# A change to a kernel

A Trainium2 kernel in raw Bass. Each change is traced through the code before it is run; then its result is given, and at the end why.

## The inputs

From the reference program:

~~~python
D_MODEL = 2048
BATCH = 1
SEQ = 512
DEPTH = 1
D_MIX = D_MODEL
NSA_HEADS = 8
NSA_KV_HEADS = 2
NSA_GROUP = NSA_HEADS // NSA_KV_HEADS
NSA_HEAD_DIM = 128
NSA_WIDTH = NSA_HEADS * NSA_HEAD_DIM
NSA_KV_WIDTH = NSA_KV_HEADS * NSA_HEAD_DIM
CMP_BLOCK = 32
CMP_STRIDE = 16
SLC_BLOCK = 64
SLC_TOP_N = 16
WINDOW = 512
SLC_QBLK = 64
WIN_QBLK = 128
RWKV_WIDTH = D_MIX - NSA_WIDTH
RWKV_HEAD_DIM = 64
RWKV_HEADS = RWKV_WIDTH // RWKV_HEAD_DIM
DECAY_LORA = 64
AAA_LORA = 64
SHIFT_COLS = 3 * RWKV_WIDTH + DECAY_LORA + AAA_LORA
NUM_BUCKETS = 32
MAX_DISTANCE = 1024
NORM_EPS = 1e-6
RWKV_GN_EPS = 64e-5
COL_Q = NSA_WIDTH
COL_KV = 6 * NSA_KV_WIDTH
COL_GATE = 3 * NSA_HEADS
COL_ZA = NSA_WIDTH
COL_ZB = RWKV_WIDTH
IN_COLS = COL_Q + COL_KV + COL_GATE + COL_ZA + SHIFT_COLS + COL_ZB
DEPTH_2 = 2
CHUNK = 64
Q_BLOCK = 128
N_MIXERS = 2
EPS = 1e-6
A_HEADS = 16
A_NOPE = 128
A_ROPE = 64
A_QK = A_NOPE + A_ROPE
A_V = 128
A_Q_LORA = 512
A_KV_LORA = 512
A_WIDTH = A_HEADS * A_V
def setup_inputs(seed=0):
    out = dict(first_inputs(seed))
    for name, value in second_inputs(seed + 1).items():
        if name != "x":
            out[name + "_2"] = value
    return out
def setup_inputs(seed=0):
    import zlib
    import numpy as np
    out = dict(_drawn_inputs(seed))
    spreads = {}
    factors = {'cmp_pos_k': 8.0,
     'rwkv_ln_b': 3.672,
     'a_norm_2': 8.0,
     'a_q_norm_2': 8.0,
     'a_kv_norm_2': 8.0,
     'a_q_gain_2': 8.0,
     'a_k_gain_2': 8.0,
     'b_norm_2': 4.89,
     'b_q_gain_2': 8.0,
     'b_k_gain_2': 8.0,
     'b_lambda_q2_2': 36.07,
     'b_lambda_k2_2': 9.693,
     'b_subln_2': 178.058,
     'b_lambda_q1_2': 2.824,
     'b_lambda_k1_2': 5.071}
    for name, (base, spread) in spreads.items():
        noise = np.random.default_rng([zlib.crc32(name.encode()), seed]).standard_normal(out[name].shape)
        drawn = base * np.exp(spread * noise) if base else spread * noise
        out[name] = __import__('jax').numpy.asarray(drawn.astype(out[name].dtype))
    for name, factor in factors.items():
        out[name] = (out[name] * factor).astype(out[name].dtype)
    return out
~~~

## The kernel

This version passes the check below. Parts that the changes do not touch are left out, as marked.

~~~python
from contextlib import ExitStack, contextmanager
import numpy as np
import concourse.bass as bass
from concourse import mybir
F32 = mybir.dt.float32
F32R = mybir.dt.float32r
I32 = mybir.dt.int32
ALU = mybir.AluOpType
ACT = mybir.ActivationFunctionType
AX = mybir.AxisListType.X
P = 128
T = 512
# ... lines 13 to 21 left out
RW = 1024
NPAIR = RW // P
# ... lines 24 to 118 left out
class Kernel:
    def __init__(self, nc, ctx, dram):
# ... lines 121 to 125 left out
        self.XH = self.sb("XH", [P, KT, T], F32R)
        at.append(aligned(nc))
        self.XL = self.sb("XL", [P, KT, T], F32R)
# ... lines 129 to 132 left out
        self.C = self.sb("C", [P, nconst])
# ... lines 134 to 138 left out
        self.PSB = [ctx.enter_context(nc.psum_tensor(f"PS{i}", [P, T], F32)) for i in range(8)]
        self.PROJ = nc.dram_tensor("proj_scratch", [NPROJ, P, T], F32).ap()
        self.RESD = nc.dram_tensor("residual_scratch", [KT, P, T], F32).ap()
        self.MIXD = [nc.dram_tensor(f"mixed_scratch_{x}", [KT, P, T], F32).ap() for x in ("hi", "lo")]
# ... lines 143 to 159 left out
    def sb(self, name, shape, dt=F32):
        return self.ctx.enter_context(self.nc.sbuf_tensor(name, shape, dt))
    def sem(self, name):
        if self.scoped is None:
            return self.ctx.enter_context(self.nc.semaphore(name))
        self.scoped.append(self.nc.alloc_semaphore(name=name))
        return self.scoped[-1]
# ... lines 167 to 176 left out
    def prm(self, name, i=0):
        return self.PRM[:, bass.ds(i + PC[name], 1)]
# ... lines 179 to 187 left out
def f32(ap):
    return ap.bitcast(F32)
# ... lines 190 to 213 left out
def start(k, st, res_out):
    nc, d, B, C = k.nc, k.d, k.PSB, k.c
# ... lines 216 to 241 left out
    def low(engine, c, done):
        engine.tensor_tensor(k.XL[:, c, :], TM[c % 4], f32(k.XH[:, c, :]), ALU.subtract).then_inc(done, 1)
    with nc.Block() as block:
# ... lines 245 to 271 left out
        def _(pe):
# ... lines 273 to 279 left out
                        last = nc.tensor.transpose(TURN[g][:, c * P:(c + 1) * P], X[:, b, (4 * g + c) * P:(4 * g + c + 1) * P], C("ident"))
                    last.then_inc(turned, 1)
            pe.wait_ge(g_in, 16)
            nc.tensor.transpose(ROWB[:, 0:NG1], rows[0:NG1, 0, :], C("ident")[0:NG1, 0:NG1]).then_inc(g_t, 1)
# ... lines 284 to 295 left out
                last = nc.tensor.transpose(TURN[0][:, b * P:(b + 1) * P], rows[:, b, :], C("ident"))
# ... lines 297 to 299 left out
        def _(act):
# ... lines 301 to 306 left out
            def to_high(c):
                act.wait_ge(scaled, c + 1)
                A(k.XH[:, c, :], TM[c % 4], ACT.Copy).then_inc(high, 1)
# ... lines 310 to 328 left out
        def _(dve):
            V = nc.vector
            def factor(b):
# ... lines 332 to 334 left out
                V.tensor_scalar(DG[:, b, :], C("ident"), R4[:, b:b + 1], None, ALU.mult).then_inc(diag, 1)
            def scale(c):
# ... lines 337 to 341 left out
                V.scalar_tensor_tensor(out=TM[c % 4], in0=k.RES[:, c, :], scalar=k.prm("pre_g", c), in1=RSB[:, :], op0=ALU.mult, op1=ALU.mult).then_inc(scaled, 1)
# ... lines 343 to 376 left out
        self.by = {}
# ... lines 378 to 413 left out
    def matmuls(self, pe, n, bank, xh, xl, k0, start, stop, part=None):
# ... lines 415 to 507 left out
def nsa(k, st, tiles, ntile, res_out):
    nc, d = k.nc, k.d
    B, C = k.PSB, k.c
    room = Room(k, 8 * T)
    E = room.tiles(NH)
# ... lines 513 to 521 left out
    Z, EV, S = room.tiles(2), room.tiles(2), room.tiles(3)
# ... lines 523 to 540 left out
    h_mm, c_c, s_s, hb, o_mm, o_c = (k.sem("cmp_" + x) for x in ("hidden", "const", "sigmoid", "silu", "out", "copied"))
# ... lines 542 to 544 left out
    s_out, s_xh, s_xl, o_spill = (k.sem("nsa_" + x) for x in ("out", "hi", "lo", "spilled"))
    evac_d, a_sig, pair_in = k.sem("nsa_evacuated"), k.sem("nsa_sigmoid"), k.sem("nsa_pair_in")
# ... lines 547 to 565 left out
    with nc.Block() as block:
        @block.sync
        def _(sp):
# ... lines 569 to 584 left out
            def store(t):
                sp.wait_ge(evac_d, t + 1)
                j = features.index(t) % 2
                sp.dma_start(k.PROJ[tiles[t][1], :, :], EV[:, j, :]).then_inc(ev_out[j], 16)
            def spill(h):
                sp.wait_ge(s_xl, h + 1)
                for x in range(2):
                    sp.dma_start(k.MIXD[x][h, :, :], HL[:, x, :]).then_inc(o_spill, 16)
# ... lines 593 to 633 left out
            sp.wait_ge(o_spill, 32 * NH)
# ... lines 635 to 643 left out
        def _(pe):
            mm = nc.tensor.matmul
            def unit(u):
                t = u // 2
                if u % 2 == 0 and t >= 2:
                    pe.wait_ge(evac_d, t - 1)
# ... lines 650 to 661 left out
            def hidden(n):
                pe.wait_ge(w1_in, 32 * n + 32)
                pe.wait_ge(pos_c, n + 1)
                pe.wait_ge(evac_d, 2 * n + 2)
                if n:
                    pe.wait_ge(hb, 1)
# ... lines 668 to 670 left out
            def compressed(n):
                pe.wait_ge(hb, n + 1)
# ... lines 673 to 681 left out
            def turned_values(n):
                pe.wait_ge(evac_d, (where[VS0], where[VS0 + 1], where[VW0], where[VW0 + 1], where[G0])[n] + 1)
# ... lines 684 to 690 left out
                    last = nc.tensor.transpose(B[2 + n % 2][:, tb * P:tb * P + rows], src[0:rows, tb * P:(tb + 1) * P], C("ident")[0:rows, 0:rows])
                last.then_inc(v_t, 1)
            def scores(n):
# ... lines 694 to 700 left out
                if n % NI == 0:
                    pe.wait_ge(evac_d, where[Q0 + h] + 1)
# ... lines 703 to 711 left out
                    last = nc.tensor.transpose(B[2 + n % 2][0:w, kb * P:(kb + 1) * P], S[:, n % 3, kb * P:kb * P + w], C("ident"))
# ... lines 713 to 751 left out
        def _(act):
            A = nc.scalar.activation
            def silu(n):
                act.wait_ge(c_c, n + 1)
                if n:
                    act.wait_ge(hb, 1)
                A(SIGM, B[4][:, 0:NG], ACT.Sigmoid, bias=CST).then_inc(s_s, 1)
            def sigmoid(t):
# ... lines 760 to 762 left out
                if kind == "gates":
                    A(TM[0:NGATE, :], bank[0:NGATE, :], ACT.Sigmoid).then_inc(a_sig, 1)
# ... lines 765 to 768 left out
                A(Z[:, h % 2, :], bank[:, :], ACT.Sigmoid).then_inc(a_sig, 1)
# ... lines 770 to 783 left out
            def high(h):
                act.wait_ge(s_out, h + 1)
                if h:
                    act.wait_ge(o_spill, 32 * h)
# ... lines 788 to 817 left out
        def _(dve):
            V = nc.vector
            TTn, STT, TS = V.tensor_tensor, V.scalar_tensor_tensor, V.tensor_scalar
            def evac(t):
# ... lines 822 to 847 left out
                else:
                    dve.wait_ge(a_sig, sigmoids.index(t) + 1)
                    if kind == "gates":
                        V.tensor_copy(TM[0:NGATE, :], TM[0:NGATE, :]).then_inc(evac_d, 1)
                    else:
                        z = Z[:, (c - ZA0) % 2, :]
                        TTn(z, bank, z, ALU.mult).then_inc(evac_d, 1)
                    return
                V.tensor_copy(out, bank).then_inc(evac_d, 1)
# ... lines 857 to 863 left out
            def hidden(n):
# ... lines 865 to 872 left out
                STT(out=HB, in0=B[4][:, 0:NG], scalar=CST, in1=SIGM, op0=ALU.add, op1=ALU.mult).then_inc(hb, 1)
# ... lines 874 to 887 left out
            def bias(n):
# ... lines 889 to 898 left out
                STT(out=S[:, j, 0:w], in0=B[n % 2][:, 0:w], scalar=SCALE, in1=bb, op0=ALU.mult, op1=ALU.add).then_inc(s_b, 1)
# ... lines 900 to 914 left out
            def output(h):
                dve.wait_ge(s_pv, 3 * h + 3)
                dve.wait_ge(evac_d, where[ZA0 + h] + 1)
# ... lines 918 to 954 left out
class Marks:
    def __init__(self, k, tag, **order):
        self.order = {e: {n: j + 1 for j, n in enumerate(names)} for e, names in order.items()}
        self.sem = {e: k.sem(f"{tag}_{e}") for e in order}
        self.n = {e: len(names) for e, names in order.items()}
        self.next = dict.fromkeys(order, 0)
    def wait(self, eng, i, *steps):
        for s in steps if i >= 0 else ():
            e, name = s.split(".")
            eng.wait_ge(self.sem[e], i * self.n[e] + self.order[e][name])
    def did(self, instruction, e, name):
        assert self.order[e][name] == self.next[e] % self.n[e] + 1, (e, name, self.next[e] % self.n[e])
        self.next[e] += 1
        instruction.then_inc(self.sem[e], 1)
def rwkv(k, st, tiles, first, OU):
# ... lines 970 to 978 left out
    AR = k.STG
# ... lines 980 to 990 left out
    SQ = take(T)
    VB = SQ
# ... lines 993 to 998 left out
    OMK = take(NPAIR)
    QT, Y = take(T), take(T)
    EV = room.tiles(2)
    NL = len(LEVELS)
    C, B = k.c, k.PSB
# ... lines 1004 to 1007 left out
    N = Marks(k, "rwkvp",
              pe=["zw", "za", "ss", "rk", "tV", "tB", "tK", "tA", "bs"],
              act=["sgw", "sqk", "sga", "root", "rb", "ew", "ewi", "ewp", "am", "tokV", "tokB", "tokK", "tokA"],
              dve=["z0", "dr", "mr", "dk", "mk", "dv", "mv", "nmax", "nrec", "scan", "lp", "kn", "ba", "bt", "kp", "kt", "at", "rt", "bo", "wc", "bon"])
    G = Marks(k, "rwkvg", pe=["g0", "g1", "g2", "g3", "lm"], dve=["gb0", "gb1", "gb2", "gb3", "t0a", "tt0a", "t0b"])
    S = Marks(k, "rwkvs",
              pool=[f"lot{l}" for l in levels],
              pe=[f"{x}{h}{l}" for l in levels[:-1] for x in "xt" for h in halves] + ["uv"] + [f"{x}{h}{NL - 1}" for x in "xt" for h in halves] + ["pt0", "pt1", "gt0", "h0", "gt1", "h1", "q", "y"] + [f"s{c}" for c in range(1, NCH - 1)] + ["yf"],
              act=[f"xc{h}{l}" for l in levels for h in halves] + ["uvc", "ptc0", "ptc1"],
              dve=[f"ta{h}{l}" for l in levels for h in halves] + ["gti", "hb", "qt"] + [f"su{c}" for c in range(1, NCH - 1)])
    E = Marks(k, "rwkvy", pe=["cen", "var", "vt"], act=["yy", "sqy", "yc", "vsqrt", "vb", "xh"], dve=["ve", "vrec", "yn", "yb", "yz", "xl"])
    w_m, w_t, col_zero = k.sem("rwkv_lora_mixed"), k.sem("rwkv_lora_tanh"), k.sem("rwkv_col_zero")
    ld, z_in = k.sem("rwkv_in"), k.sem("rwkv_z_in")
    s_store = [k.sem(f"rwkv_stored{j}") for j in range(2)]
    evac_d, a_sig, o_spill, x_back, xa_back = (k.sem("rwkv_" + x) for x in ("evacuated", "sigmoid", "spilled", "x_back", "xa_back"))
    FBK = 4
    KEPT = 3
    NT = [2, 2, 2, 2, 2, 2, 1, 0]
    PRE = 4
    NU = 2 * len(tiles)
    W0 = NU
    OUTB = out_banks(k)
# ... lines 1030 to 1035 stand in the diff
        return first + PRE + sum(NT[:i]) + j if j < NT[i] else None
    def stored(eng, t):
        m = t - first
        eng.wait_ge(s_store[m % 2], 16 * (m // 2) + 16)
    def blk(b):
        return slice(b * P, (b + 1) * P)
# ... lines 1042 to 1049 left out
    with nc.Block() as block:
        @block.sync
        def _(sp):
            def load(i):
# ... lines 1054 to 1057 left out
                for n, c0 in enumerate((R0, K0, V0)):
                    sp.dma_start(IN[:, n, 1:T + 1], k.PROJ[c0 + i, :, :]).then_inc(ld, 16)
                for e, w in ((0, "rwkv_w2"), (1, "rwkv_a2")):
                    sp.dma_start(W2[rows(e), :], d[w][0, :, i * P:(i + 1) * P]).then_inc(ld, 16)
            def gate(i):
                E.wait(sp, i - 1, "dve.xl")
                if 1 <= i <= NPAIR - KEPT:
# ... lines 1065 to 1070 stand in the diff
                sp.dma_start(k.PROJ[tiles[t][1], :, :], EV[:, m, :]).then_inc(s_store[m], 16)
            def spill(i):
                E.wait(sp, i, "dve.xl")
                for x, buf in enumerate((SQ, Z)):
                    sp.dma_start(k.MIXD[x][NPAIR + i, :, :], buf).then_inc(o_spill, 16)
# ... lines 1076 to 1080 left out
            for i in range(NPAIR):
                if i + 1 < NPAIR:
                    load(i + 1)
                for j in range(4):
# ... lines 1085 to 1088 left out
                    if j == 1 and 2 <= i < NPAIR - KEPT + 2:
                        spill(i - 2)
                    if j == 2 and tile(i, 0) is not None:
                        store(tile(i, 0))
                    if j == 3 and i:
                        gate(i - 1)
# ... lines 1095 to 1108 stand in the diff
        @block.gpsimd
        def _(pool):
            for i in range(NPAIR):
                for l in levels:
                    if l == 1:
                        G.wait(pool, i, "dve.gb3")
                        S.wait(pool, i - 1, f"pe.x1{NL - 1}")
                    elif l > 2:
# ... lines 1117 to 1119 left out
        def _(pe):
# ... lines 1121 to 1132 left out
            def piece(i, j):
                u = unit(i, j // 2)
                if u is None:
                    return
                t = u // 2
                if u % 2 == 0 and j % 2 == 0 and t > first:
                    pe.wait_ge(evac_d, t - first)
# ... lines 1140 to 1151 stand in the diff
                if j % 2 == 0 and j:
                    pe.wait_ge(evac_d, j // 2)
                st.matmuls(pe, u, B[FBK], k.XHT, k.XLT, 8 * (u % 2), u % 2 == 0, u % 2 == 1)
            def decays(i, e):
                if e == 0:
# ... lines 1157 to 1160 left out
                    N.wait(pe, i - 1, "act.tokA")
# ... lines 1162 to 1164 left out
            def key_sums(i):
# ... lines 1166 to 1168 left out
                for b in range(TB):
                    last = mm(B[6 if i else 5][:, 2 * b:2 * b + 2], SQN[:, blk(b)], C("cmask"), start=True, stop=True)
                N.did(last, "pe", "ss")
            def key_roots(i):
                N.wait(pe, i, "act.rb")
                S.wait(pe, i - 1, "act.uvc")
                for b in range(TB):
                    last = nc.tensor.transpose(B[7][:, blk(b)], RB[:, blk(b)], C("ident"))
# ... lines 1177 to 1182 left out
            def bs_turned(i):
                E.wait(pe, i - 2, "dve.yn")
# ... lines 1185 to 1192 left out
            def gram(i, g):
                if g < 2:
                    S.wait(pe, i - 1, ("dve.gti", "dve.hb")[g])
# ... lines 1196 to 1202 left out
            def lower(i):
                S.wait(pe, i - 1, "dve.qt")
                G.did(each(range(NCH), lambda c, e: mm(B[0][rows(e), tok(c)], AR[rows(e), 0, tok(c)], SQN[rows(e), tok(c)], start=True, stop=True)), "pe", "lm")
            def products(i, l):
                for h in halves:
                    S.wait(pe, i, f"pool.lot{l}")
                    if l == 1:
                        G.wait(pe, i, "dve.t0b")
                        S.wait(pe, i - 1, "dve.qt", f"dve.su{NCH - 2}")
# ... lines 1212 to 1228 left out
            def solved(i):
                S.wait(pe, i, "act.uvc")
                N.wait(pe, i, "act.tokA")
                for h in halves:
                    S.wait(pe, i, f"dve.ta{h}{NL - 1}")
                    S.did(each(range(HC), lambda c, e: mm(B[h][rows(e), blk(c)], TT[rows(e), h, 1, c, :], TOK[rows(e), 0:2, HC * h + c, :], start=True, stop=True)), "pe", f"pt{h}")
# ... lines 1235 to 1254 left out
            def state(i, c):
                S.wait(pe, i, "dve.hb" if c == 1 else f"dve.su{c - 1}")
                prev = HB[:, 0, :] if c == 1 else ST[:, c, :]
                S.did(each((c,), lambda c, e: mm(B[1][rows(e), 0:CH], GTI[rows(e), c, :], prev[rows(e), :], start=True, stop=True)), "pe", f"s{c}")
            def from_state(i):
                S.wait(pe, i, "dve.qt", f"dve.su{NCH - 2}")
# ... lines 1261 to 1263 left out
                S.did(each(range(1, NCH), one), "pe", "yf")
            def centred(i):
                E.wait(pe, i, "act.yy")
                if i + 1 < NPAIR:
# ... lines 1268 to 1273 stand in the diff
                for b in range(TB):
                    last = mm(B[5][:, 2 * b:2 * b + 2], SQ[:, blk(b)], C("cmask"), start=True, stop=True)
                E.did(last, "pe", "var")
            def out_roots(i):
# ... lines 1278 to 1286 stand in the diff
            ahead(2)
            decays(0, 1)
            key_sums(0)
            ahead(3)
            key_roots(0)
# ... lines 1292 to 1299 left out
                gram(0, g)
            lower(0)
            ahead(6)
            ahead(7)
            for i in range(NPAIR):
# ... lines 1305 to 1316 stand in the diff
                    if l == 1 and tail:
                        centred(i - 1)
                    if l in (2, 3) and more:
                        decays(i + 1, l - 2)
                    if l == 3 and tail:
# ... lines 1322 to 1344 left out
                    ks_turned(i + 1)
                    as_turned(i + 1)
                from_state(i)
                if more:
                    bonus_sums(i + 1)
# ... lines 1350 to 1362 stand in the diff
        def _(act):
            A = nc.scalar.activation
            act.wait_ge(w_m, 2)
            A(TW[0:64, :], TW[0:64, :], ACT.Tanh).then_inc(w_t, 1)
            def gates(i, e):
                if e == 0:
# ... lines 1369 to 1371 left out
                    N.did(A(LW, B[6][:, :], ACT.Sigmoid, bias=k.prm("w0", i)), "act", "sgw")
                else:
                    N.wait(act, i, "pe.za")
                    N.did(A(AS, B[6][:, :], ACT.Sigmoid, bias=k.prm("a0", i)), "act", "sga")
# ... lines 1376 to 1378 left out
            def sigmoid(t):
# ... lines 1380 to 1385 left out
                A(EV[:, m % 2, :], B[FBK][:, :], ACT.Sigmoid).then_inc(a_sig, 1)
            def squares(i):
# ... lines 1388 to 1390 left out
                N.did(A(SQN, M[:, 1, :], ACT.Square, scale=k.prm("k_k", i)), "act", "sqk")
# ... lines 1392 to 1399 left out
            def exps(i):
# ... lines 1401 to 1405 left out
                N.did(A(L, AS, ACT.Identity, scale=k.prm("k_a", i), bias=OMK[:, i:i + 1]), "act", "am")
# ... lines 1407 to 1410 left out
            def out_copy(i):
                S.wait(act, i, "pe.yf")
                E.wait(act, i - 1, "act.xh", "dve.xl")
                E.did(A(Y, B[5][:, :], ACT.Copy), "act", "yy")
            def out_squares(i):
                E.wait(act, i, "pe.cen")
                E.wait(act, i - 1, "pe.vt")
                if 1 <= i <= NPAIR - KEPT:
                    act.wait_ge(o_spill, 32 * i)
                E.did(A(SQ, B[7][:, :], ACT.Square), "act", "sqy")
                E.did(A(Y, B[7][:, :], ACT.Copy), "act", "yc")
# ... lines 1422 to 1424 left out
            def out_spread(i):
                E.wait(act, i, "dve.vrec", "pe.var")
                E.did(A(VB.rearrange("p (b e f) -> p b e f", b=TB, e=2), wide(RQ[:, 2, :, :]), ACT.Copy), "act", "vb")
            def high(i):
                E.wait(act, i, "dve.yz")
                if i < NPAIR - KEPT:
                    E.wait(act, i, "pe.vt")
                    x = r32(SQ)
                else:
                    act.wait_ge(st.s_used, NU)
                    x = k.XH[:, i + NPAIR, :]
                E.did(A(x, Y, ACT.Copy), "act", "xh")
# ... lines 1437 to 1457 left out
            for i in range(NPAIR):
# ... lines 1459 to 1481 left out
                S.wait(act, i - 1, "pe.pt1")
# ... lines 1483 to 1514 left out
        def _(dve):
            V = nc.vector
            TTn, STT, TS = V.tensor_tensor, V.scalar_tensor_tensor, V.tensor_scalar
# ... lines 1518 to 1521 left out
            STT(out=TW, in0=M[:, 0, :], scalar=k.prm("mu", 24), in1=WA[:, 1:T + 1], op0=ALU.mult, op1=ALU.add).then_inc(w_m, 1)
            TS(OMK, k.PRM[:, PC["k_a"]:PC["k_a"] + NPAIR], -1.0, 1.0, ALU.mult, ALU.add).then_inc(w_m, 1)
# ... lines 1524 to 1528 left out
            def mixed(i, n):
# ... lines 1530 to 1540 left out
                N.did(STT(out=M[:, n, :], in0=DT, scalar=k.prm("mu", i + mu), in1=IN[:, n, 1:T + 1], op0=ALU.mult, op1=ALU.add), "dve", "m" + x)
# ... lines 1542 to 1552 left out
            def unit_keys(i):
                N.wait(dve, i, "pe.rk")
                N.did(STT(out=KK, in0=M[:, 1, :], scalar=k.prm("k_k", i), in1=B[7][:, :], op0=ALU.mult, op1=ALU.mult), "dve", "kn")
# ... lines 1556 to 1566 left out
            def removals(i):
# ... lines 1568 to 1570 left out
                N.did(STT(out=AR[:, 0, :], in0=KK, scalar=-1.0, in1=EWP, op0=ALU.mult, op1=ALU.mult), "dve", "at")
            def queries(i):
                S.wait(dve, i - 1, "dve.qt")
                G.wait(dve, i - 1, "pe.g3")
                N.did(TTn(AR[:, 1, :], M[:, 0, :], EW, ALU.mult), "dve", "rt")
            def bonus(i):
                N.wait(dve, i, "dve.at")
                N.did(STT(out=EWP, in0=M[:, 0, :], scalar=k.prm("r_k", i), in1=M[:, 1, :], op0=ALU.mult, op1=ALU.mult), "dve", "bo")
# ... lines 1579 to 1583 left out
            def gram(i):
# ... lines 1585 to 1591 left out
                S.wait(dve, i - 1, "pe.pt1")
# ... lines 1593 to 1608 left out
            def state_inputs(i):
                S.wait(dve, i, "pe.gt1")
                S.did(TTn(GTI, B[2][:, :].rearrange("p (c f) -> p c f", f=CH), eye(NCH), ALU.add), "dve", "gti")
# ... lines 1612 to 1614 left out
                S.did(TTn(HB, B[3][:, :].rearrange("p (c f) -> p c f", f=CH), WC2[i % 2].unsqueeze(2).broadcast_to([P, NCH, CH]), ALU.mult), "dve", "hb")
                S.wait(dve, i, "pe.q")
                S.did(TTn(QT, B[0][:, :], AR[:, 1, :], ALU.add), "dve", "qt")
            def state(i, c):
                S.wait(dve, i, f"pe.s{c}")
                if c == 1:
                    S.wait(dve, i, "dve.hb")
                S.did(STT(out=ST[:, c + 1, :], in0=B[1][:, 0:CH], scalar=WC2[i % 2][:, c:c + 1], in1=HB[:, c, :], op0=ALU.mult, op1=ALU.add), "dve", f"su{c}")
            def out_means(i):
                E.wait(dve, i, "pe.var")
                E.did(TS(RQ[:, 2, :, :], B[5][:, 0:2 * TB].rearrange("p (b e) -> p b e", e=2), 1.0 / 64, GN_EPS, ALU.mult, ALU.add), "dve", "ve")
            def out_recip(i):
                E.wait(dve, i, "act.vsqrt")
# ... lines 1628 to 1634 stand in the diff
            def out_gated(i):
                E.wait(dve, i, "dve.yb")
                dve.wait_ge(z_in, i * 16 + 16)
                E.did(TTn(Y, Y, Z, ALU.mult), "dve", "yz")
            def low(i):
                E.wait(dve, i, "act.xh")
                hi, lo = (SQ, r32(Z)) if i < NPAIR - KEPT else (f32(k.XH[:, i + NPAIR, :]), k.XL[:, i + NPAIR, :])
                E.did(TTn(lo, Y, hi, ALU.subtract), "dve", "xl")
# ... lines 1643 to 1645 left out
            def evac(t):
# ... lines 1647 to 1651 left out
                if tiles[t][0] == "zb":
                    dve.wait_ge(a_sig, sigmoids.index(t) + 1)
                    TTn(ev, bank, ev, ALU.mult).then_inc(evac_d, 1)
                else:
                    if m >= 2:
                        dve.wait_ge(s_store[m % 2], 16 * (m // 2))
                    V.tensor_copy(ev, bank).then_inc(evac_d, 1)
# ... lines 1659 to 1688 left out
            for i in range(NPAIR):
                more, tail = i + 1 < NPAIR, i > 0
# ... lines 1691 to 1744 left out
            i = NPAIR - 1
# ... lines 1746 to 1753 left out
class Angles:
# ... lines 1755 to 1804 left out
        self.step(dve, V.tensor_scalar(KF, ANG, -float(np.pi), TWO_PI, ALU.is_lt, ALU.mult))
        self.step(dve, V.tensor_tensor(ANG, ANG, KF, ALU.add))
        self.step(dve, V.tensor_scalar(out, ANG, 3.1415925, -3.1415925, ALU.min, ALU.max))
    def sines(self, act):
        act.wait_ge(self.s_step, 10 + 2 * 12 + 1)
# ... lines 1810 to 1816 stand in the diff
def mixed_out(k, st, OU, angles):
    nc = k.nc
    Y = k.AR[:, 8 * T:24 * T].rearrange("p (c t) -> p c t", t=T)
    SQ, ACC = k.STG, k.AR[:, 30 * T:31 * T]
    OUTB = out_banks(k)
    W0 = OU[0, 0]
    EPSC, RT4 = k.AR[:, ARENA - 8:ARENA - 7], k.AR[:, ARENA - TB:ARENA]
    SUM, RSB = k.PSB[1], k.PSB[4]
    m_evac, m_sq, m_acc, x_in, m_eps, m_sum, m_root, m_rec, m_diag = (k.sem("mix_" + x) for x in (
        "evacuated", "square", "added", "res_in", "eps", "summed", "root", "recip", "diagonal"))
# ... lines 1827 to 1829 left out
    with nc.Block() as block:
# ... lines 1831 to 1838 left out
        def _(pe):
# ... lines 1840 to 1845 left out
            for j, x in enumerate((ACC, SQ[:, 1, :])):
# ... lines 1847 to 1857 left out
        def _(act):
            for n in range(KT):
# ... lines 1860 to 1864 left out
                nc.scalar.activation(SQ[:, n % 2, :], Y[:, n, :], ACT.Square).then_inc(m_sq, 1)
# ... lines 1866 to 1883 left out
        def _(dve):
            nc.vector.memset(EPSC, EPS).then_inc(m_eps, 1)
            for n in range(KT):
# ... lines 1887 to 1889 left out
                nc.vector.tensor_copy(Y[:, n, :], OUTB[n % 4][:, :]).then_inc(m_evac, 1)
# ... lines 1891 to 1906 left out
            nc.vector.tensor_tensor(SQ[:, 0, :].rearrange("p (b t) -> p b t", t=P), k.c("ident").unsqueeze(1).broadcast_to([P, TB, P]), RT4.unsqueeze(2).broadcast_to([P, TB, P]), ALU.mult).then_inc(m_diag, 1)
# ... lines 1908 to 1941 left out
def latent(k, st, units, res_out):
    nc, d = k.nc, k.d
    B, C = k.PSB, k.c
# ... lines 1945 to 1956 left out
    QRG, KR, SQ, SWS = tiles(2), tiles(2), tiles(3), take(T)
# ... lines 1958 to 1969 left out
    Y = k.AR[:, 8 * T:24 * T].rearrange("p (c t) -> p c t", t=T)
# ... lines 1971 to 1974 left out
    SQO, ACC = k.STG, KPR
# ... lines 1976 to 1982 left out
    N = Marks(k, "mlap",
              pe=["k0", "k1", "kn", "rk0", "rk1", "qr", "qn0", "sw", "qn1", "qrs", "qns"],
              act=["sk0", "sk1", "rootk", "sqr", "sq0", "sq1", "rootq"],
              dve=["ck0", "ck1", "meank", "reck", "dg0", "dg1", "kg0", "kr0", "kg1", "kr1", "qg", "cq0", "sws", "qc", "qa", "cq1", "meanr", "meanq", "recq", "rq"])
    V_ = Marks(k, "mlav", pe=["a", "b"], act=["a", "b"])
    S = Marks(k, "mlas", pe=[f"s{u}" for u in steps], dve=[f"{x}{u}{e}" for u in steps for e in heads for x in "bm"], act=[f"x{u}{e}" for u in steps for e in heads])
    R = Marks(k, "mlat", dve=[f"{x}{u}{e}" for u in steps for e in heads for x in "rp"], pe=[f"t{u}{e}" for u in steps for e in heads], act=[f"c{u}{e}" for u in steps for e in heads])
    for i in range(NP):
        st.by[KU[i]] = lambda eng, i=i: N.wait(eng, i, "pe.k1")
        st.by[QRU[i]] = lambda eng, i=i: N.wait(eng, i, "pe.qr")
        st.by[QNU[i]] = lambda eng, i=i: N.wait(eng, i, "pe.qn1")
        st.by[VU[i]] = lambda eng, i=i: V_.wait(eng, i, "pe.b")
    O = Marks(k, "mlao", pe=["v0", "v1"], dve=["o0", "o1", "lo"], act=["hi"])
    kp_q, kp_s, kp_m, kp_c, gk = (k.sem("kpe_" + x) for x in ("square", "step", "mul", "sums", "gains"))
    a_evac, a_sig, a_sq, a_sum, a_mean, a_root, a_rec, a_norm, a_hi, a_lo = (k.sem("lat_" + x) for x in (
# ... lines 1998 to 2005 left out
    o_spill, x_back = k.sem("mla_out_spilled"), k.sem("mla_x_back")
    rt_in, rt_out = ([k.sem(f"mla_res_{x}{j}") for j in range(6)] for x in ("in", "out"))
    o_evac, o_sq, o_hi, o_lo, o_acc = (k.sem("mla_out_" + x) for x in ("evacuated", "square", "high", "low", "added"))
    def rows(e):
        return slice(64 * e, 64 * e + 64)
    def blk(b):
        return slice(b * P, (b + 1) * P)
# ... lines 2013 to 2016 left out
    def spilled(i):
        return 4 <= i < NP - 2
    NSPILL = NP - 6
    with nc.Block() as block:
        @block.sync
        def _(sp):
# ... lines 2023 to 2025 left out
            def gates(i):
                if i >= 2:
                    O.wait(sp, i - 2, "dve.lo")
                    if spilled(i - 2):
                        sp.wait_ge(o_spill, 32 * (i - 5))
# ... lines 2031 to 2035 left out
            def spill(i):
                O.wait(sp, i, "dve.lo")
                for x, buf in enumerate((HI, Z[i % 2])):
                    sp.dma_start(k.MIXD[x][slot(i):slot(i) + 2, :, :].rearrange("c p t -> p c t"), buf).then_inc(o_spill, 16)
            def back():
                V_.wait(sp, NP - 1, "pe.b")
                sp.wait_ge(o_spill, 32 * NSPILL)
                for x in halves:
                    sp.dma_start(f32(k.RESR[:, 8 * x:8 * x + 2 * NSPILL, :]), k.MIXD[x][0:2 * NSPILL, :, :].rearrange("c p t -> p c t")).then_inc(x_back, 16)
# ... lines 2045 to 2094 left out
        def _(pe):
            mm = nc.tensor.matmul
            ident = C("ident")
# ... lines 2098 to 2184 left out
            def out_unit(n, h, part=None):
                if h == 1 and n < 3:
                    if n == 0:
                        N.wait(pe, NP - 1, "dve.meanq")
                        O.wait(pe, 3, "dve.lo")
                    else:
                        V_.wait(pe, NP - 1, f"act.{'ab'[n - 1]}")
                elif h == 1:
                    pe.wait_ge(o_evac, n - 2)
                elif n == 0 and part == 0:
                    pe.wait_ge(x_back, 32)
                elif n == 0 and part == 1:
                    O.wait(pe, NP - 1, "dve.lo")
                st.matmuls(pe, OU[n, h], OBK[n % 3], *XO[h], 0, h == 1, h == 0, part)
# ... lines 2199 to 2292 left out
        def _(act):
# ... lines 2294 to 2327 left out
            def high(i):
                O.wait(act, i, "dve.o1")
                if spilled(i):
                    if spilled(i - 1):
                        act.wait_ge(o_spill, 32 * (i - 4))
# ... lines 2333 to 2346 left out
            def sigmoid(t):
# ... lines 2348 to 2351 left out
                A(SG[g % 2], GT[:, g % 2, :], ACT.Sigmoid).then_inc(a_sig, 1)
# ... lines 2353 to 2360 left out
            def square_and_high(n):
                act.wait_ge(h_add, n + 1)
                A(k.XHT[n], k.RES[:, n, :], ACT.Copy, scale=k.prm("a_norm", n)).then_inc(h_hi, 1)
# ... lines 2364 to 2428 left out
            for n in range(KT):
# ... lines 2430 to 2436 left out
                A(NHI[n], RT[n % 6], ACT.Copy, scale=k.prm("b_norm", n)).then_inc(o_hi, 1)
# ... lines 2438 to 2447 left out
        def _(dve):
            V = nc.vector
            TTn, STT, TS = V.tensor_tensor, V.scalar_tensor_tensor, V.tensor_scalar
# ... lines 2451 to 2538 left out
            def out_low(n):
                dve.wait_ge(o_hi, n + 1)
                STT(out=NLO[n], in0=RT[n % 6], scalar=k.prm("b_norm", n), in1=f32(NHI[n]), op0=ALU.mult, op1=ALU.subtract).then_inc(o_lo, 1)
# ... lines 2542 to 2548 left out
            def gated(t):
                g = t - KPE_TILE - 1
                dve.wait_ge(a_sig, g + 1)
                TTn(GT[:, g % 2, :], GT[:, g % 2, :], SG[g % 2], ALU.mult).then_inc(a_gate, 1)
            def residual(n):
                STT(out=Y[:, n, :], in0=Y[:, n, :], scalar=k.prm("post_g", n), in1=OB[:, :], op0=ALU.mult, op1=ALU.mult).then_inc(h_y, 1)
            def residual_add(n):
                dve.wait_ge(h_y, n + 1)
                TTn(k.RES[:, n, :], k.RES[:, n, :], Y[:, n, :], ALU.add).then_inc(h_add, 1)
            def residual_low(n):
                dve.wait_ge(h_hi, n + 1)
                STT(out=k.XLT[n], in0=k.RES[:, n, :], scalar=k.prm("a_norm", n), in1=f32(k.XHT[n]), op0=ALU.mult, op1=ALU.subtract).then_inc(h_lo, 1)
# ... lines 2561 to 2566 left out
            def normed(x):
# ... lines 2568 to 2572 left out
                for c in range(4 * x, 4 * x + 4):
                    STT(out=RAW[:, c, :], in0=RAW[:, c, :], scalar=k.prm(("q_norm", "kv_norm")[x], c % 4), in1=RN, op0=ALU.mult, op1=ALU.mult).then_inc(a_norm, 1)
# ... lines 2575 to 2578 left out
            def rotary_key_gain():
                dve.wait_ge(kp_q, 1)
                TS(KPR, KPR, k.prm("k_gain", 1), None, ALU.mult).then_inc(kp_s, 1)
# ... lines 2582 to 2596 left out
            TTn(GK, k.prm("k_gain", 0), k.prm("q_gain", 0), ALU.mult).then_inc(gk, 1)
# ... lines 2598 to 2677 left out
NFIRST = 5
# ... lines 2679 to 2692 left out
def layer3(k, st, units, carry):
    nc, d = k.nc, k.d
    B, C = k.PSB, k.c
    HALF = range(2)
    NS = 2 * TB
    XH, XL, ACC = carry
# ... lines 2699 to 2716 left out
    SQ, HL = tiles(2, 2), tiles(4, 2)
# ... lines 2718 to 2739 left out
    a_kroot, a_exp, a_pt, a_sq, a_root, a_rs, a_sig, a_os, a_oroot, a_hi, a_lam, a_oc = (s("d_act_" + x) for x in (
        "key_roots", "exps", "pt", "squares", "roots", "norm", "sigmoid", "out_squares", "out_root", "out_high", "lambda", "out_copied"))
    o_spill, x_back, rt_in = s("d_out_spilled"), [s(f"d_x_back{j}") for j in range(3)], [s(f"d_res_in{j}") for j in range(4)]
# ... lines 2743 to 2746 left out
    def blk(b):
        return slice(b * P, (b + 1) * P)
# ... lines 2749 to 2757 left out
    with nc.Block() as block:
        @block.sync
        def _(sp):
# ... lines 2761 to 2764 left out
            def spill(b):
                sp.wait_ge(v_lo, 2 * b + 2)
                for x in HALF:
                    sp.dma_start(OUTD[x][2 * b:2 * b + 2, :, :].rearrange("c p t -> p c t"), HL[:, 2 * x:2 * x + 2, :]).then_inc(o_spill, 16)
# ... lines 2769 to 2773 left out
            sp.wait_ge(o_spill, 32 * (BH - 2))
            for hi, g in BACK:
                st.used(sp, U0 + NPU - (1 if g == 2 else 2))
                lo = f32(k.ARR[:, 4 * g:4 * g + 4, :])
                for x, X in enumerate((f32(hi), lo)):
                    sp.dma_start(X, OUTD[x][4 * g:4 * g + 4, :, :].rearrange("c p t -> p c t")).then_inc(x_back[g], 16)
# ... lines 2780 to 2800 left out
        def _(pe):
# ... lines 2802 to 2808 left out
            def scores(a, u):
                if u == 0:
                    pe.wait_ge(v_key, 2 * a + 2)
                for c in HALF:
                    if nth(a, u):
                        pe.wait_ge(v_bias, 2 * nth(a, u) - 1 + c)
                    mm(SB[c][:, :], QN[a % 2][:, c, blk(u)], KN[a % 2][:, c, :], start=True, stop=True).then_inc(p_scores, 1)
# ... lines 2816 to 2820 left out
                    last = nc.tensor.transpose(TBK[:, blk(b)], S_[:, nth(a, u) % 3, 0, blk(b)], C("ident"))
# ... lines 2822 to 2846 left out
            def sums(p, n, x0, done):
# ... lines 2848 to 2856 left out
                last.then_inc(done, 1)
# ... lines 2858 to 2863 left out
            def value_unit(p, u):
                for c in HALF:
                    if u == 0:
                        pe.wait_ge(v_evac, evacs(p, 2 + c))
                    last = st.tokens(pe, U0 + 16 * p + 8 + u, FB[c], (2 * c, 2 * c + 1), XH, XL, 4 * u, u == 0, u == 3)
# ... lines 2869 to 2872 left out
            def row_norm():
                mm(OB[0][:, :], C("ones"), ACC, start=True, stop=True).then_inc(p_rs, 1)
                for b in range(TB):
                    last = mm(OB[1][:, b:b + 1], ACC[:, blk(b)], C("ones", 0, 1), start=True, stop=True)
                last.then_inc(p_rs, 1)
            def out_unit(n, h, part=None):
                if h == 0 and part != 1:
                    if n < 2:
                        pe.wait_ge(x_back[0], 32)
                        pe.wait_ge(v_evac, NPU // 2 + n - 1)
                    elif n < 4:
                        pe.wait_ge(v_o, 2 * (BH - 1))
                    elif n == 4:
                        pe.wait_ge(a_oroot, BH)
                    else:
                        pe.wait_ge(v_evac, NPU // 2 + n - NFIRST + 1)
                if h == 0 and n == 0 and part == 1:
                    pe.wait_ge(x_back[1], 32)
                if h == 1 and n == 0:
                    pe.wait_ge(x_back[2], 32)
                    pe.wait_ge(v_lo, 2 * BH)
                st.matmuls(pe, OU[n, h], OUB[n % NFIRST], XH, XL, 8 * h, h == 0, h == 1, part)
            def out_turned(n):
# ... lines 2896 to 2898 left out
                for b in range(TB):
                    last = nc.tensor.transpose(TBK[:, blk(b)], OT[n % 2][:, blk(b)], C("ident"))
# ... lines 2901 to 2938 left out
                    turned(a, 3)
            a, b = BH - 1, BH - 2
            scores(a, 0)
            values(b)
            scores(a, 1)
# ... lines 2944 to 2960 stand in the diff
                    out_unit(n, 0)
                out_unit(n, 1)
                if n:
                    out_turned(n - 1)
# ... lines 2965 to 2971 left out
        def _(act):
# ... lines 2973 to 2980 left out
            def copy(a, u):
# ... lines 2982 to 2986 left out
                Ac(PT[:, :, blk(u)], TBK[:, :].rearrange("p (b t) -> p b t", t=P), ACT.Copy).then_inc(a_pt, 1)
# ... lines 2988 to 3004 left out
            def sigmoid(p, j):
# ... lines 3006 to 3008 left out
                Ac(SG[:, j, :], Z[p % 2][:, j, :], ACT.Sigmoid).then_inc(a_sig, 1)
# ... lines 3010 to 3018 left out
            def high(b):
                for j in HALF:
                    act.wait_ge(v_oz, 2 * b + j + 1)
                    if b >= BH - 2:
                        st.used(act, U0 + NPU - 1)
                        x = XH[2 * b + j]
                    else:
                        if b:
                            act.wait_ge(o_spill, 32 * b)
# ... lines 3028 to 3037 left out
            for p in range(BH):
                a, b, m = p - 1, p - 2, U0 + 16 * p + 3
                st.split_high(act, m)
                if p:
                    sigmoid(p - 1, 1)
# ... lines 3043 to 3119 left out
        def _(dve):
            V = nc.vector
            TTn, STT, TS = V.tensor_tensor, V.scalar_tensor_tensor, V.tensor_scalar
            for j in HALF:
                TTn(LM[:, j:j + 1], k.prm("lam", 2 * j), k.prm("lam", 2 * j + 1), ALU.mult).then_inc(v_lam, 1)
            V.memset(LM[:, 6:7], EPS).then_inc(v_lam, 1)
            TTn(LM[:, 7:8], k.prm("bq_gain"), k.prm("bk_gain"), ALU.mult).then_inc(v_lam, 1)
# ... lines 3127 to 3178 left out
            def gate(p, c):
                dve.wait_ge(a_sig, 2 * p + c + 1)
                z = Z[p % 2][:, c, :]
                TTn(z, z, SG[:, c, :], ALU.mult).then_inc(v_gate, 1)
            def bias(a, u):
# ... lines 3184 to 3188 left out
                for c in HALF:
                    dve.wait_ge(p_scores, 2 * g + c + 1)
                    STT(out=S_[:, g % 3, c, :], in0=SB[c][:, :], scalar=RQ[a % 2][:, c * TB + u:c * TB + u + 1], in1=DM[:, u, :], op0=ALU.mult, op1=ALU.subtract).then_inc(v_bias, 1)
# ... lines 3192 to 3197 left out
            def difference(a, u):
# ... lines 3199 to 3208 left out
                STT(out=x, in0=S_[:, g % 3, 1, :], scalar=MX[:, 24 + j:25 + j], in1=x, op0=ALU.mult, op1=ALU.add).then_inc(v_prob, 1)
# ... lines 3210 to 3217 left out
            def keys(p):
                for c in HALF:
                    dve.wait_ge(v_dg, 2 * p + c + 1)
                    x = KN[p % 2][:, c, :]
                    STT(out=x, in0=x, scalar=LM[:, 7:8], in1=SQ[:, c, :], op0=ALU.mult, op1=ALU.mult).then_inc(v_key, 1)
            def output(b):
# ... lines 3224 to 3227 left out
                for j in HALF:
                    STT(out=TM[:, j, :], in0=ob(b)[j][:, :], scalar=k.prm("subln", j), in1=RS, op0=ALU.mult, op1=ALU.mult).then_inc(v_o, 1)
                for j in HALF:
                    dve.wait_ge(v_o, 2 * b + j + 1)
                    STT(out=TM[:, j, :], in0=TM[:, j, :], scalar=1.0 - LAM_INIT, in1=Z[b % 2][:, j, :], op0=ALU.mult, op1=ALU.mult).then_inc(v_oz, 1)
            def low(b):
                for j in HALF:
                    dve.wait_ge(a_hi, 2 * b + j + 1)
                    if b >= BH - 2:
                        TTn(XL[2 * b + j], TM[:, j, :], f32(XH[2 * b + j]), ALU.subtract).then_inc(v_lo, 1)
                    else:
                        TTn(r32(HL[:, 2 + j, :]), TM[:, j, :], HL[:, j, :], ALU.subtract).then_inc(v_lo, 1)
            def out_evac(n):
# ... lines 3241 to 3244 left out
                TTn(OT[n % 2], OUB[n % NFIRST][:, :], RT[n % 4], ALU.add).then_inc(v_evac, 1)
# ... lines 3246 to 3338 left out
    last = diff_units(st, dram["b_w_in_2"][0, :, :], dram["b_w_out_2"][0, :, :])
# ... lines 3340 to 3351 left out
def dump(k):
    nc = k.nc
    o = k.sem("dumped")
    with nc.Block() as block:
        @block.sync
        def _(sp):
            sp.dma_start(k.d["out"][0, :, :].rearrange("(a b) n -> a (b n)", a=P), (k.RES if k.dump_res else f32(k.XH[:, :, :]))[:, :, :].rearrange("p k t -> p (k t)")).then_inc(o, 16)
# ... lines 3359 to 3371 left out
~~~

## The check

Each version is built for the chip and then run in the instruction-level simulator with its race detector on. The run must end, and the outputs must be finite and agree with the reference within bounds. A version can fail by a data race, a semaphore race, a deadlock, NaN or inf, wrong values, a read of memory that it has not written, or a refusal by the build. The simulator fills memory that was never written with NaN and refuses most reads of bytes that still belong to an earlier tile.

## Change 1, to the kernel above

~~~diff
--- before.py
+++ after.py
@@ -1030,6 +1030,8 @@
     assert first + PRE + sum(NT) == len(tiles)
     where = {c: t for t, (_, c, _) in enumerate(tiles)}
     sigmoids = [t for t in range(first, len(tiles)) if tiles[t][0] == "zb"]
+    def root_bank(i):
+        return B[6] if i + 2 < NPAIR else B[7]
     def unit(i, j):
         return 2 * (first + PRE + sum(NT[:i])) + j if j < 2 * NT[i] else None
     def tile(i, j):
@@ -1065,6 +1067,9 @@
                     sp.wait_ge(o_spill, 32 * i)
                 stored(sp, where[ZB0 + i])
                 sp.dma_start(Z, k.PROJ[ZB0 + i, :, :]).then_inc(z_in, 16)
+            def back(x, a, b, done):
+                X_ = (k.XH, k.XL)[x]
+                sp.dma_start(f32(X_[:, a:b, :]), k.MIXD[x][a:b, :, :].rearrange("c p t -> p c t")).then_inc(done, 16)
             def store(t):
                 sp.wait_ge(evac_d, t - first + 1)
                 m = (t - first) % 2
@@ -1095,14 +1100,21 @@
                 if i == NPAIR - 2:
                     sp.wait_ge(st.s_used, NU)
                     sp.wait_ge(o_spill, 32 * (NPAIR - KEPT))
-                    for a, b, back in ((0, NPAIR, xa_back), (NPAIR, 2 * NPAIR - KEPT, x_back)):
-                        for x, X_ in enumerate((k.XH, k.XL)):
-                            sp.dma_start(f32(X_[:, a:b, :]), k.MIXD[x][a:b, :, :].rearrange("c p t -> p c t")).then_inc(back, 16)
+                    back(0, 0, 4, xa_back)
+                    S.wait(sp, i, "pe.pt1")
+                    back(1, 0, 4, xa_back)
+                    S.wait(sp, i, "pe.y")
+                    back(0, 4, NPAIR, xa_back)
+                    S.wait(sp, i, "pe.s4")
+                    back(1, 4, NPAIR, xa_back)
             for u in range(W0 + 4, W0 + 7):
                 st.load(sp, u)
+            S.wait(sp, NPAIR - 1, "pe.x12")
+            back(0, NPAIR, 2 * NPAIR - KEPT, x_back)
+            S.wait(sp, NPAIR - 1, "pe.x14")
+            back(1, NPAIR, 2 * NPAIR - KEPT, x_back)
             gate(NPAIR - 1)
             st.load(sp, W0 + 7)
-            sp.wait_ge(xa_back, 32)
             sp.wait_ge(x_back, 32)
             for m in range(2):
                 sp.wait_ge(s_store[m], 16 * ((len(tiles) - first + 1 - m) // 2))
@@ -1140,12 +1152,15 @@
                 st.matmuls(pe, u, B[FBK], k.XHT, k.XLT, 8 * (u % 2), u % 2 == 0, u % 2 == 1, j % 2)
             def out_half(n, part):
                 i = NPAIR - 1
+                if n == 0:
+                    pe.wait_ge(xa_back, 32 * part + 32)
                 if part == 0:
                     if n == 0:
-                        pe.wait_ge(xa_back, 32)
                         pe.wait_ge(evac_d, len(tiles) - first)
+                    elif n == 1:
+                        N.wait(pe, i, "act.tokA")
                     else:
-                        S.wait(pe, i, ("dve.qt", "dve.gti", "dve.hb")[n - 1])
+                        S.wait(pe, i, ("dve.gti", "dve.hb")[n - 2])
                 st.matmuls(pe, OU[n, 0], OUTB[n], k.XHT, k.XLT, 0, True, False, part)
             def ahead(j):
                 u = 2 * first + j
@@ -1268,6 +1283,7 @@
                     N.wait(pe, i + 1, "dve.bon")
                 else:
                     S.wait(pe, i, "act.uvc")
+                    E.wait(pe, i - 1, "dve.yn")
                 E.did(mm(B[7][:, :], C("cen"), Y, start=True, stop=True), "pe", "cen")
             def variances(i):
                 E.wait(pe, i, "act.sqy")
@@ -1278,9 +1294,11 @@
                 E.wait(pe, i, "act.vb")
                 if i + 2 < NPAIR:
                     N.wait(pe, i + 2, "dve.nmax")
+                elif i + 1 < NPAIR:
+                    S.wait(pe, i + 1, "act.uvc")
                 E.wait(pe, i - 1, "dve.yn")
                 for b in range(TB):
-                    last = nc.tensor.transpose(B[6][:, blk(b)], VB[:, blk(b)], C("ident"))
+                    last = nc.tensor.transpose(root_bank(i)[:, blk(b)], VB[:, blk(b)], C("ident"))
                 E.did(last, "pe", "vt")
             ahead(1)
             decays(0, 0)
@@ -1305,12 +1323,14 @@
                 more, tail = i + 1 < NPAIR, i > 0
                 piece(i, 0)
                 piece(i, 1)
+                if not more:
+                    out_half(0, 0)
                 for l in levels:
                     products(i, l)
                     if l > 1:
                         piece(i, l)
                     if not more and l in (2, 4):
-                        out_half(0, l // 2 - 1)
+                        out_half(l // 2 - 1, 2 - l // 2)
                     sums(i, l)
                     if l == 4:
                         value_scores(i)
@@ -1350,13 +1370,12 @@
                     for g in range(4):
                         gram(i + 1, g)
                     lower(i + 1)
-            out_half(1, 0)
+            out_half(1, 1)
             centred(NPAIR - 1)
-            out_half(1, 1)
+            out_half(2, 0)
             variances(NPAIR - 1)
-            out_half(2, 0)
+            out_half(2, 1)
             out_roots(NPAIR - 1)
-            out_half(2, 1)
             for part in range(2):
                 out_half(3, part)
         @block.scalar
@@ -1628,7 +1647,7 @@
                 E.did(V.reciprocal(RQ[:, 2, :, :], RQ[:, 3, :, :]), "dve", "vrec")
             def out_normed(i):
                 E.wait(dve, i, "pe.vt")
-                E.did(STT(out=Y, in0=Y, scalar=k.prm("ln_w", i), in1=B[6][:, :], op0=ALU.mult, op1=ALU.mult), "dve", "yn")
+                E.did(STT(out=Y, in0=Y, scalar=k.prm("ln_w", i), in1=root_bank(i)[:, :], op0=ALU.mult, op1=ALU.mult), "dve", "yn")
             def out_bonus(i):
                 E.wait(dve, i, "dve.yn")
                 E.did(STT(out=Y, in0=Y, scalar=k.prm("ln_b", i), in1=BON2[i % 2], op0=ALU.add, op1=ALU.add), "dve", "yb")
@@ -1810,7 +1829,7 @@
         for x in (self.SIN, self.COS):
             self.k.nc.scalar.activation(x, x, ACT.Sin).then_inc(self.s_sine, 1)
 def out_banks(k):
-    return [k.PSB[j] for j in (4, 0, 2, 3)]
+    return [k.PSB[j] for j in (4, 6, 2, 3)]
 def first_out_units(st, w):
     order = [(n, 0) for n in range(4)] + [(n, 1) for n in range(4)] + [(n, h) for n in range(4, KT) for h in range(2)]
     return {(n, h): st.add(w, n * P, 8 * h, 8) for n, h in order}
@@ -2944,17 +2963,18 @@
             turned(a, 0)
             out_sums(b)
             scores(a, 2)
+            out_unit(0, 0, 0)
             turned(a, 1)
             scores(a, 3)
+            out_unit(1, 0, 0)
             turned(a, 2)
-            out_unit(0, 0, 0)
+            out_unit(0, 0, 1)
             turned(a, 3)
-            out_unit(1, 0, 0)
+            out_unit(1, 0, 1)
             values(a)
-            out_unit(0, 0, 1)
+            out_unit(2, 0)
             out_sums(a)
-            out_unit(1, 0, 1)
-            for n in range(2, NFIRST):
+            for n in range(3, NFIRST):
                 out_unit(n, 0)
             for n in range(KT):
                 if n >= NFIRST:
~~~

### Trace

1. The hunks in order.
- `root_bank(i)`: B[6] for i up to 5, B[7] for i = 6 and 7 (NPAIR = 8).
- SP helper `back(x, a, b, done)`: one DMA from MIXD[x] into XH or XL chunks a:b, +16 on `done`.
- SP tail of pair 6: two `xa_back` DMAs become four, over chunks 0:4 and 4:8, with waits on `pe.pt1`, `pe.y`, `pe.s4` between them. The `x_back` DMAs (chunks 8:13) move after the W0+4..W0+6 loads, behind `pe.x12` and `pe.x14` of pair 7. The final `sp.wait_ge(xa_back, 32)` goes.
- `out_half`: waits `xa_back` at `32 * part + 32` for n = 0; n = 1 waits `act.tokA`; n = 2 and 3 wait `dve.gti` and `dve.hb`.
- `centred(7)`: additional wait on `dve.yn` of pair 6.
- `out_roots`: output bank by `root_bank`, and for pair 6 an additional wait on `act.uvc` of pair 7.
- PE schedule: `out_half(0, 0)` before the levels of pair 7, then (0,1), (1,0), (1,1), (2,0), (2,1), (3,*).
- DVE `out_normed`: reads `root_bank(i)`.
- `out_banks`: (4, 6, 2, 3) in place of (4, 0, 2, 3).
- `layer3`: partial output units are moved earlier, and unit (2,0) precedes `out_sums(a)`.

2. Schedule arithmetic for `out_half(l // 2 - 1, 2 - l // 2)`. For l = 2 it gives (0, 1), for l = 4 it gives (1, 0). Together with (0,0) before the loop and (1,1), (2,0), (2,1), (3,0), (3,1) after it, each of four units gets part 0 and then part 1. Nothing is doubled or missed, and the weight units are consumed in the order W0, W0+1, W0+2, W0+3.

3. Is bank 6 free for unit 1? `root_bank(5)` is B[6]. `vt` of pair 5 writes it and `yn` of pair 5 reads it. `bs_turned(7)` contains `E.wait(pe, i - 2, "dve.yn")`, which is `yn` of pair 5, ahead of pair 7's body. Pair 6 and 7 roots go to B[7]. Gate readers of B[6] in pair 7 are `sgw` and `sga`, earlier in ACT's mark order than `tokA`, so the `act.tokA` wait covers them. Some DVE users of that bank stand in lines left out, and `bs_turned` and the `bon` chain are only partly printed. No conflict is shown.

4. Is bank 7 ordered for pairs 6 and 7? `cen` of pair 6 writes B[7], and ACT reads it in `sqy` and `yc`. `vt` of pair 6 waits `act.vb`, later than `yc` in ACT's order. The wait on `act.uvc` of pair 7 clears the solve's use of the bank. `yn` of pair 6 then reads B[7], and `centred(7)` has `E.wait(pe, i - 1, "dve.yn")` before overwriting. `vt` of pair 7 waits `yn` of pair 6 and `act.vb` of pair 7. This chain closes, provided `out_roots(6)` is called after `uv` in PE's stream. That call is in lines left out, so a deadlock there cannot be tested.

5. The four `xa_back` DMAs. SP, in its pair 6 tail, runs:
- D1 `back(0, 0, 4, xa_back)`: XH chunks 0:4.
- wait `pe.pt1`, then D2 `back(1, 0, 4, xa_back)`: XL 0:4.
- wait `pe.y`, then D3 `back(0, 4, NPAIR, xa_back)`: XH 4:8.
- wait `pe.s4`, then D4 `back(1, 4, NPAIR, xa_back)`: XL 4:8.
The full total is 64. PE's `out_half(0, 0)` waits `xa_back` at 32 and should be released by D1 plus D2. `out_half(0, 1)` waits 64, which only all four can give, so that one is exact.

6. Can the wait at 32 be met by other increments? Between D2 and D3 SP waits only on PE's mark `pe.y` of pair 6. That mark depends on PE's arithmetic, and neither ACT nor PE nor SP waits on `xa_back` before it. So D3 can be issued while D1 or D2 is in flight. The same holds for D4, whose gate is `pe.s4` of pair 6. By the time PE reaches `out_half(0, 0)` in pair 7, it has itself produced `pt1`, `y` and `s4` of pair 6, so all four may be in flight together.

7. Does queue order rescue it? All four are issued from SP, but the Trainium skill's DMA page says completion is not FIFO per issuing engine: each of up to 16 SDMA engines posts its own +1, and two in-flight DMAs sharing one semaphore can fill one another's count. Example: engines 0 to 7 have finished D1, D2 and D3 (24) while engines 8 to 15 have finished only D1 (8). The sum is 32, the wait passes, and half of D2's XL chunks 0:4 have not landed. `st.matmuls(..., 0, True, False, 0)` would then read XL bytes that D2 is still writing. The intermediate 32 is thus not proof of D1 and D2.

8. How did the old text stand? It put two DMAs on `xa_back` and waited for 32, the total of that semaphore, and used a distinct `x_back` for the later range. `layer3` likewise keeps `x_back[g]` per group. The new text breaks that property, since the total rises to 64 while a wait at 32 stays.

9. Removed `sp.wait_ge(xa_back, 32)`. PE's wait at 64 in `out_half(0, 1)` comes before later PE work, so the completion of D1..D4 is still observed before the block ends. `x_back` has two DMAs and one wait at 32, its total, so it is exact.

10. SP progress. The `x12` and `x14` waits of pair 7 need PE past `out_half(0, 0)` and `out_half(0, 1)`, which need D1..D4, issued earlier, and unit W0, whose load is not behind these waits in the printed lines. `gate(7)` comes after `x14`, and `z_in` for pair 7 is consumed only in its output phase. No cycle appears.

11. `mixed_out` cycles `OUTB[n % 4]` through banks 4, 6, 2, 3; SUM is bank 1 and RSB bank 4, so bank 6 collides with neither. Its waits are as before.

12. `layer3`: the unit order stays (0,0) part 0, (1,0) part 0, (0,0) part 1, (1,0) part 1, (2,0). Unit (0,0) waits `x_back[0]` at 32, which needs `o_spill` at 32*(BH-2) and use of unit U0+NPU-2, none depending on `scores(a, 3)`. Unit (2,0) waits `v_o` at 2*(BH-1), the output of b, after `out_sums(b)` was issued. `OUB` is left out, so its bank choice is not checked. No fault is shown.

13. Weighing. The one printed fault is the shared `xa_back`: a wait at 32 that D3 or D4 can help to meet. It exists in program structure, so a race detector should report it whatever the timing. The resulting read of XL in flight is a consequence of the same wait. Bank and deadlock suspicions rest on unseen lines and rank lower. The forecast is a semaphore race at `out_half(0, 0)`.

Verdict before the run: it fails with a semaphore race (chance of passing: 12 in 100).

### Result

The version failed with a semaphore race.

~~~text
SemaphoreRace: PE (I-11911) waits for semaphore $131 rwkv_xa_back >= 32, which can be met by SP (I-6665) (incremented it to 16), SP (I-6667) (incremented it to 32) and also by SP (I-6669) (incremented it to 48), SP (I-6671) (incremented it to 64): on hardware the wait may pass after either.
~~~

## Trying a fix

Steps 6 to 8 of the trace found it. SP's I-6665 and I-6667, the first two `back` calls, bring `rwkv_xa_back` to 16 and 32; I-6669 and I-6671, the calls over `4, NPAIR`, can also meet PE's wait at 32. Each pair of transfers needs its own count, which keeps all four free to overlap.

~~~diff
--- before.py
+++ after.py
@@ -1020,5 +1020,5 @@
     ld, z_in = k.sem("rwkv_in"), k.sem("rwkv_z_in")
     s_store = [k.sem(f"rwkv_stored{j}") for j in range(2)]
-    evac_d, a_sig, o_spill, x_back, xa_back = (k.sem("rwkv_" + x) for x in ("evacuated", "sigmoid", "spilled", "x_back", "xa_back"))
+    evac_d, a_sig, o_spill, x_back, xa_back, xb_back = (k.sem("rwkv_" + x) for x in ("evacuated", "sigmoid", "spilled", "x_back", "xa_back", "xb_back"))
     FBK = 4
     KEPT = 3
@@ -1105,7 +1105,7 @@
                     back(1, 0, 4, xa_back)
                     S.wait(sp, i, "pe.y")
-                    back(0, 4, NPAIR, xa_back)
+                    back(0, 4, NPAIR, xb_back)
                     S.wait(sp, i, "pe.s4")
-                    back(1, 4, NPAIR, xa_back)
+                    back(1, 4, NPAIR, xb_back)
             for u in range(W0 + 4, W0 + 7):
                 st.load(sp, u)
@@ -1154,5 +1154,5 @@
                 i = NPAIR - 1
                 if n == 0:
-                    pe.wait_ge(xa_back, 32 * part + 32)
+                    pe.wait_ge((xa_back, xb_back)[part], 32)
                 if part == 0:
                     if n == 0:
~~~

Each semaphore now receives two increments of 16 and is waited for at 32, its total, so no later transfer can fill either count. PE takes both waits in `out_half(0, 0)` and `out_half(0, 1)`, so all four transfers are still observed before the block ends. One more semaphore is used; the number 131 against 256 suggests room. The larger risk is a second fault in the moved use of banks 6 and 7 or in `layer3`, where left-out lines decide. Chance of passing: 77 in 100.

The patched version passed the check.

The pass confirms that the shared count was the fault, and the simulator shows none behind it; the patched version was not run on a chip. The patch cures the fault and adds no order between the four transfers: each wait asks for its semaphore's whole total. A second semaphore was one way, not the only one: a wait by SP for `xa_back` at 32 before the third `back` call would also make the count exact, but it would hold the third transfer until the first two have landed. It gives up no part of the change, only one more semaphore. The moved uses of banks 6 and 7 and the `layer3` order passed with it, but no run tested them alone.

## Why change 1 failed

The deciding rule is from the Trainium skill's page on DMA: a DMA's 16 increments come from SDMA engines that finish independently, and two DMAs in flight on one semaphore can fill each other's count. Before the change the wait was for the semaphore's whole total. A chip would be exposed too: the matmuls of part 0 could read XH or XL chunks that have not landed. No run on a chip is shown here.

The trace in hindsight. The forecast before the first run holds, for the right cause. Steps 6 and 7 decided it: no completion wait stands between the second and third DMA, and 8 engines at three increments plus 8 at one give 32. The patched version also supports the closures of steps 3, 4 and 12 and the absence of a deadlock in step 10, in the simulator, since its patch touches only `xa_back` and its new partner. Steps 3, 4 and 12 rested in part on left-out lines: the `bon` chain, the place where `out_roots(6)` is called, and the banks of `OUB`.

To carry over. When one group of DMAs on a semaphore is split into several with waits at partial totals, check that some engine waits for each partial total and that this wait is ordered before the first DMA of the next group is issued; otherwise wait for the whole total or give each group its own semaphore.
